# A change to a kernel

A Trainium2 kernel in Tile. Each change is traced through the code before it is run; then its result is given, and at the end why.

## The inputs

From the reference program:

~~~python
D_MODEL = 2048
BATCH = 1
SEQ = 256
DEPTH = 1
HEAD_DIM = 128
N_ATT_HEADS = D_MODEL // (2 * HEAD_DIM)
N_RET_HEADS = D_MODEL // (2 * HEAD_DIM)
D_ATT = N_ATT_HEADS * HEAD_DIM
D_RET = N_RET_HEADS * HEAD_DIM
D_MIX = D_ATT + D_RET
D_IN_PROJ = 3 * D_ATT + 4 * D_RET
DILATED_PATTERNS = ((128, 1), (512, 4), (2048, 16))
RET_CHUNK = 128
D_FF = -(-(8 * D_MODEL) // (3 * 256)) * 256
EPS = 1e-6
kernel_name = 'hybrid_dilated_attn_retention_block'
_drawn_inputs = setup_inputs
def setup_inputs(seed: int = 0) -> dict:
    key = jax.random.key(seed)
    ks = jax.random.split(key, 16)
    f32 = jnp.float32
    nrm = lambda k, shape, scale: jax.random.normal(k, shape, f32) * scale
    gain = lambda k, shape: 1.0 + 0.01 * jax.random.normal(k, shape, f32)
    base = np.log(-np.log(1.0 - 2.0 ** (-5.0 - np.arange(N_RET_HEADS)))).astype(np.float32)
    base = jnp.asarray(base)[None, :]
    return {
        'x': jax.random.normal(ks[0], (BATCH, SEQ, D_MODEL), f32),
        'norm_mix_w': gain(ks[1], (DEPTH, D_MODEL)),
        'w_in': nrm(ks[2], (DEPTH, D_MODEL, D_IN_PROJ), D_MODEL ** -0.5),
        'ret_decay_fwd': base + 0.05 * jax.random.normal(ks[3], (DEPTH, N_RET_HEADS), f32),
        'ret_decay_bwd': base + 0.05 * jax.random.normal(ks[4], (DEPTH, N_RET_HEADS), f32),
        'ret_norm_w': gain(ks[5], (DEPTH, D_RET)),
        'w_out': nrm(ks[6], (DEPTH, D_MIX, D_MODEL), D_MIX ** -0.5),
        'norm_ffn_w': gain(ks[7], (DEPTH, D_MODEL)),
        'w_gate': nrm(ks[8], (DEPTH, D_MODEL, D_FF), D_MODEL ** -0.5),
        'w_up': nrm(ks[9], (DEPTH, D_MODEL, D_FF), D_MODEL ** -0.5),
        'w_down': nrm(ks[10], (DEPTH, D_FF, D_MODEL), D_FF ** -0.5),
        'norm_final_w': gain(ks[11], (D_MODEL,)),
    }
def setup_inputs(seed=0):
    import zlib
    import numpy as np
    out = dict(_drawn_inputs(seed))
    spreads = {}
    factors = {'norm_mix_w': 5.845, 'ret_norm_w': 8.0, 'norm_ffn_w': 8.0, 'norm_final_w': 5.812}
    for name, (base, spread) in spreads.items():
        noise = np.random.default_rng([zlib.crc32(name.encode()), seed]).standard_normal(out[name].shape)
        drawn = base * np.exp(spread * noise) if base else spread * noise
        out[name] = __import__('jax').numpy.asarray(drawn.astype(out[name].dtype))
    for name, factor in factors.items():
        out[name] = (out[name] * factor).astype(out[name].dtype)
    return out
~~~

## The kernel

This version passes the check below.

~~~python
import math
from contextlib import ExitStack
import concourse.bass as bass
import concourse.tile as tile
from concourse import mybir
from concourse._compat import with_exitstack
from concourse.masks import make_identity
F32 = mybir.dt.float32
F32R = mybir.dt.float32r
AF = mybir.ActivationFunctionType
ALU = mybir.AluOpType
AX = mybir.AxisListType
P = 128
D = 2048
S = 256
DH = 128
NH = 8
FF = 5632
EPS = 1e-6
KT = D // P
NB = 512
SCALE = DH ** -0.5
NEG = -1e30
GROUPS = ((0, 4, 4), (4, 8, 4), (8, 11, 2))
INPUT = (((0, 0), (1, 0)), ((2, 0), (2, 1)), ((0, 1), (1, 1)), ((3, 0), (4, 0)), ((5, 0), (6, 0)), ((3, 1), (4, 1)), ((5, 1), (6, 1)))
KIND_IN = ("in0", "in1", "in2", "in2", "in_c", "in", "in2")
AHEAD = 3
MAIN = "1a 5a H 2a C T 3a C 6a C 7a 1b C 4a 5b C 2b 6b C 7b M C C 3b 4b"
ORDERS = {
    "in0": "C C C C N C C C C N C C C C C C C C",
    "in1": "1a 5a N C 2a C 6a C 7a 1b C 5b 3a C 6b 7b M C H 2b C T 4a C T 3b 4b",
    "in": "1a 5a H C 2a C T 3a C T C 6a C 7a M C C C 4a C C C C",
    "in2": "C 1a 5a H C 2a C T 3a C T C 6a C 7a M C C 4a C C C C",
    "in_c": "C H C T C T C C C C C C C C C C C C C",
    "out0": "1a 5a H C 2a T C 6a 7a M C 3a C 4a C C C C C C C C",
    "out1": "C 1a 5a 2a C 3a T C C 6a C 7a M C 4a C T C C C C C",
    "gu_first": "C 1a 5a C 2a T C C C T C 3a 6a C 7a C 4a M S C C C C",
    "main": MAIN,
    "short": "1a 5a H 2a C T 3a C 6a C 7a C M C 4a C C C",
    "final": "1a 5a 2a C 3a C 6a C 7a M C 4a K K K K Z",
}
def steps_of(kind):
    out, k = [], 4 * sum(w[0] == "1" for w in ORDERS[kind].split())
    for w in ORDERS[kind].split():
        if w in "CK":
            out.append((w, k))
            k += 1
        elif w[0].isdigit():
            out.append((int(w[0]), "ab".index(w[1])))
        else:
            out.append((w, 0))
    return out
def tiles_of(kind):
    out = []
    for what, n in steps_of(kind):
        if what in ("C", "K"):
            out.append(n)
        else:
            out += [(n, r, c) for r, c in {1: [(0, 0), (0, 1), (1, 1)], 2: [(1, 0)]}.get(what, [])]
    return out
def kinds_gu():
    out = []
    for lo, hi, _ in GROUPS:
        out.append(["gu_first" if fb == 0 else "main" for fb in range(lo, hi)])
    return out
def kinds_dn():
    return [["short", "final"] if s == 2 else ["main", "main"] for _, _, s in GROUPS]
@with_exitstack
def encoder_layer(ctx: ExitStack, tc: tile.TileContext, xT, x, gains, gain_f, decay, tab, bias, w_st, y):
    nc = tc.nc
    const = ctx.enter_context(tc.tile_pool(name="const", bufs=1))
    rawp = ctx.enter_context(tc.tile_pool(name="rawp", bufs=1))
    wsp = ctx.enter_context(tc.tile_pool(name="wsp", bufs=5))
    actp = ctx.enter_context(tc.tile_pool(name="actp", bufs=24))
    resp = ctx.enter_context(tc.tile_pool(name="resp", bufs=4))
    tmp = ctx.enter_context(tc.tile_pool(name="tmp", bufs=7))
    psm = ctx.enter_context(tc.tile_pool(name="banks", bufs=8, space=bass.MemoryType.PSUM))
    flat = "p f t -> p (f t)"
    homes = {"c": 4, "22": 3, "12": 2, "t": 1}
    def atile(name, home=None, dtype=F32R):
        if home:
            return rawp.tile([P, 2, 2, S], dtype, tag=f"raw{home}", name=name, bufs=homes[home])
        return actp.tile([P, 2, 2, S], dtype, tag="act", name=name)
    def ttile(name):
        return tmp.tile([P, 2, S], F32, tag="tmp", name=name)
    def ps1(name):
        return psm.tile([P, 2 * S], F32, tag="psm", name=name)
    def halves(ps):
        return ps.rearrange("p (i t) -> p i t", i=2)
    zero = actp.tile([P, NB], F32R, tag="act", name="zero")
    nc.gpsimd.memset(zero.bitcast(F32), 0.0)
    nw = const.tile([P, 2 * KT + NH], F32, name="nw")
    nc.scalar.dma_start(nw, gains)
    ident = const.tile([P, P], F32, name="ident")
    make_identity(nc, ident)
    eye = const.tile([P, P], F32R, name="eye")
    nc.scalar.activation(eye, ident, AF.Copy)
    mean_h = const.tile([P, 1], F32, name="mean_h")
    nc.gpsimd.memset(mean_h, 1.0 / DH)
    mhalf = const.tile([P, 4], F32, name="mhalf")
    nc.gpsimd.memset(mhalf, -0.5)
    rates = const.tile([P, 2 * NH], F32, name="rates")
    r1 = const.tile([P, 2], F32, name="r1")
    r2 = const.tile([P, 2], F32, name="r2")
    facs = const.tile([P, 4], F32, name="facs")
    sums_x, sums_h, sums_y = (const.tile([P, 2, 4], F32, name=f"sums_{n}") for n in "xhy")
    nc.scalar.activation(mhalf, mhalf, AF.Copy)
    queue, later, soon, slots, stream = {}, [], [], ([], []), []
    def ch(ins):
        ins = ins.ins
        if ins.engine in queue:
            tc.add_manual_dep(
                ins, queue[ins.engine].name,
                mybir.DependencyInfo(mybir.DependencyClass.NoSync, mybir.DependencyReason.DATA), reason="stream",
            )
        queue[ins.engine] = ins
    def copy(out, src, func=AF.Copy, **kw):
        ch(nc.scalar.activation(out, src, func, **kw))
    def tt(out, x, y, op):
        ch(nc.vector.tensor_tensor(out, x, y, op=op))
    def stt(out, x, s, y, op0, op1):
        ch(nc.vector.scalar_tensor_tensor(out, x, s, y, op0=op0, op1=op1))
    def halved(to, src):
        copy(to[:, :, 0, :], src)
        tt(to[:, :, 1, :], src, to[:, :, 0, :].bitcast(F32), ALU.subtract)
    def weighed(to, src, w):
        for f in range(2):
            copy(to[:, f, 0, :], src[:, f, :], scale=w[:, f:f + 1])
        for f in range(2):
            stt(to[:, f, 1, :], src[:, f, :], w[:, f:f + 1], to[:, f, 0, :].bitcast(F32), ALU.mult, ALU.subtract)
    def plus(out, other):
        if len(out.shape) == 3:
            out, other = (t.rearrange("p n c -> p (n c)") for t in (out, other))
        ch(nc.gpsimd.dma_start(out, other, accum_op=ALU.add))
    def pair_sums(t, name):
        s = ttile(f"s_{name}")
        a11, a21, a12, a22 = (t[:, f, i * P:(i + 1) * P] for f in range(2) for i in range(2))
        s5, s2, s3, s4 = (s[:, f, i * P:(i + 1) * P] for f in range(2) for i in range(2))
        a = atile(f"sa_{name}")
        def add():
            for out, p, q, op in ((s5, a22, a21, ALU.subtract), (s2, a11, s5, ALU.add),
                                  (s3, a11, a21, ALU.subtract), (s4, a12, s2, ALU.subtract)):
                tt(out, p, q, op)
        later.extend([add, lambda: halved(a, s)])
        return a
    def sums_of(parts, pairs, to):
        for p in pairs:
            t = ttile(f"whole{p}")
            def whole(p=p, t=t):
                tt(t, parts[p][:, :, 0].bitcast(F32), parts[p][:, :, 1].bitcast(F32), ALU.add)
            later.append(whole)
            to.append(pair_sums(t, f"again{p}"))
    def square(out, src, func=AF.Square, **kw):
        copy(out, src, func, **kw)
    def factor(f, sums):
        ch(nc.vector.tensor_reduce(f, sums, axis=AX.X, op=ALU.add))
        ch(nc.vector.tensor_scalar(f, f, 1.0 / D, EPS, op0=ALU.mult, op1=ALU.add))
        ch(nc.gpsimd.tensor_tensor(f, f, mhalf[:, :f.shape[1]], op=ALU.pow))
    tiles = iter([w_st[i] for i in range(w_st.shape[0])])
    class Block:
        def __init__(self, name, kind, a, sa, end, hooks=(), parts=None, opens=False, early=False):
            self.name, self.a, self.sa, self.end, self.hooks = name, a, sa, end, {k: list(v) for k, v in dict(hooks).items()}
            self.parts, self.opens, self.early = parts, opens, early
            self.banks, self.raws, self.begun, self.left, self.kept, self.share = {}, {}, set(), {}, [], {}
            self.steps = steps_of(kind)
            for what, n in self.steps:
                for r in {"C": (2, 3, 4, 8), "K": (2, 3), "Z": ()}.get(what, (what,) if isinstance(what, int) else ()):
                    self.left[r] = self.left.get(r, 0) + (3 if what in ("C", "K") else 6)
                if what == "K":
                    for r in (4, 8):
                        self.left[r] += 3
            stream.extend((self, what, n) for what, n in self.steps)
        def bank(self, r):
            if r not in self.banks:
                self.banks[r] = ps1(f"p{r}_{self.name}")
            return self.banks[r]
        def products(self, *rxw):
            for pairs in (((0, 0), (1, 0)), ((0, 1),)):
                for r, x, w in rxw:
                    for u, v in pairs:
                        self.left[r] -= 1
                        ch(nc.tensor.matmul(self.bank(r), x[u], w[v], start=r not in self.begun, stop=self.left[r] == 0))
                        self.begun.add(r)
        def done(self, *rs):
            for r in rs:
                if self.left[r] == 0:
                    i, n = {2: (0, 0), 3: (0, 1), 4: (1, 0), 8: (1, 1)}[r]
                    self.end(self, i, n, self.banks[r])
                    self.left[r] = -1
        def quarter(self, src, q):
            f, i = divmod(q, 2)
            return [src[:, f, u, i * P:(i + 1) * P] for u in range(2)]
        def raw(self, home):
            return rawp.tile([P, 2, NB], F32, tag=f"raw{home}", name=f"raw{home}_{self.name}", bufs=homes[home])
        def load(self, home):
            raw = self.raw(home)
            load = nc.sync.dma_start(raw, next(tiles).rearrange("p (n c) -> p n c", c=NB))
            if self.early:
                ch(load)
            return raw
        def halve(self, raw):
            ws = wsp.tile([P, 2, 2, NB], F32R, tag="ws", name=f"ws_{self.name}")
            halved(ws, raw)
            return ws
        def prepare(self, what, m):
            if self.opens and m == 0:
                raw, src = self.raw("c"), next(tiles)
                ws = wsp.tile([P, 2, 2, NB], F32R, tag="ws", name=f"ws_{self.name}")
                for n in range(2):
                    ch(nc.sync.dma_start(raw[:, n], src[:, n * NB:(n + 1) * NB]))
                fetch_x(1)
                part_x(0, 0)
                for n in range(2):
                    copy(ws[:, n, 0], raw[:, n])
                    tt(ws[:, n, 1], raw[:, n], ws[:, n, 0].bitcast(F32), ALU.subtract)
                return ws
            if self.opens:
                raw = self.load("c")
                if m % 2 == 0 and m < KT - 2:
                    fetch_x(m // 2 + 1)
                part_x(m // 2, m % 2)
                return self.halve(raw)
            if what == "C":
                return self.halve(self.load("c"))
            if what == "K":
                raw = self.load("c")
                out = []
                for n in range(2):
                    ws = actp.tile([P, 2, NB], F32R, tag="act", name=f"wl_{m}_{n}")
                    copy(ws[:, 0], raw[:, n])
                    tt(ws[:, 1], raw[:, n], ws[:, 0].bitcast(F32), ALU.subtract)
                    out.append(ws)
                return out
            if what == 1:
                r11, r12, r22 = (self.load(h) for h in ("c", "12", "22"))
                ws = self.halve(r11)
                t1 = self.raw("t")
                tt(t1, r11, r12, ALU.add)
                plus(r12, r22)
                for r, t in ((5, t1), (6, t1), (7, r12), (3, r22)):
                    self.raws[m, r] = t
                return ws
            if what == 2:
                self.raws[m, 2] = self.raws[m, 4] = self.load("22")
            ws = self.halve(self.raws[m, what])
            if what == 5:
                tt(self.raws[m, 5], self.raws[m, 5], self.raws[m, 3], ALU.add)
            elif what == 2:
                plus(self.raws[m, 2], self.raws[m, 6])
            return ws
        def classical(self, ws, k, i, n):
            return (2, 3, 4, 8)[2 * i + n], self.quarter(self.a[k // 2], 2 * (k % 2) + i), ws[n]
        def run(self, what, m, ws):
            if what == "M":
                self.mid()
            elif what == "C":
                ws = [[ws[:, q, v] for v in range(2)] for q in range(2)]
                each = [self.classical(ws, m, i, n) for i in range(2) for n in range(2)]
                if self.left[2] == 3:
                    for one in each:
                        self.products(one)
                else:
                    self.products(*each)
                self.done(2, 3, 4, 8)
            elif what == "K":
                self.kept.append((m, [[w[:, v] for v in range(2)] for w in ws]))
                self.products(*(self.classical(self.kept[-1][1], m, 0, n) for n in range(2)))
                self.done(2, 3)
            elif what == "Z":
                for n in range(2):
                    for k, w in self.kept:
                        self.products(self.classical(w, k, 1, n))
                    if n and self.parts == "last":
                        for u in range(2):
                            self.left[8] -= 1
                            ch(nc.tensor.matmul(self.bank(8), eye, self.residual[:, u, 0], start=False, stop=self.left[8] == 0))
                    self.done((4, 8)[n])
            elif isinstance(what, int):
                src, q = {1: (self.a, 0), 2: (self.a, 2), 3: (self.sa, 3), 4: (self.a, 3),
                          5: (self.sa, 0), 6: (self.sa, 1), 7: (self.sa, 2)}[what]
                self.products(*((what, self.quarter(src[2 * m + u], q), [ws[:, u, v] for v in range(2)]) for u in range(2)))
                if what in (2, 3, 4):
                    self.done(what)
            elif self.hooks.get(what):
                self.hooks[what].pop(0)()
        def mid(self):
            b = self.banks
            p1, u, w, z = (ttile(f"part{n}_{self.name}").rearrange(flat) for n in range(4))
            self.share = {(0, 0): p1, (1, 0): u, (0, 1): w, (1, 1): z}
            v = ttile(f"v_{self.name}").rearrange(flat)
            copy(p1, b[1])
            tt(v, p1, b[6], ALU.subtract)
            stt(w, b[5], -1.0, v, ALU.mult, ALU.subtract)
            tt(u, b[7], v, ALU.add)
            tt(z, w, b[7], ALU.subtract)
            if self.parts == "mid":
                self.add_parts()
            elif self.parts == "last":
                for i, n in ((1, 1), (0, 0), (0, 1), (1, 0)):
                    later.append(lambda o=ht[self.q + n][:, i], t=self.share[i, n]: tt(o, o, t, ALU.add))
                    if i == n == 1:
                        later.append(self.halve_residual)
                self.left[8] += 2
        def halve_residual(self):
            self.residual = actp.tile([P, 2, 1, NB], F32R, tag="act", name="residual")
            halved(self.residual.rearrange("p u n c -> p n u c"), ht[self.q + 1][:, 1:])
        def add_parts(self):
            for (i, n), t in self.share.items():
                plus(ht[self.q + n][:, i], t)
    def turned(t, p, name):
        pt = halves(ps1(f"pt_{name}{p}"))
        for f in range(2):
            for i in range(2):
                ch(nc.tensor.transpose(pt[:, f, i * P:(i + 1) * P], t(i)[:, (2 * p + f) * P:(2 * p + f + 1) * P], ident))
        return pt
    def turn(t, name, dst, w=None, sums=None, home=None):
        for p in range(2):
            pt = turned(t, p, name)
            a = atile(f"{name}_{p}", home)
            c = len(dst)
            dst.append(a)
            if sums is None:
                soon.append(lambda a=a, pt=pt, c=c: halved(a, pt) if w is None else weighed(a, pt, w[:, 2 * c:2 * c + 2]))
                continue
            o = ttile(f"o_{name}{p}")
            def take(a=a, pt=pt, c=c, o=o):
                if w is None:
                    copy(o, pt)
                else:
                    for f in range(2):
                        copy(o[:, f], pt[:, f], scale=w[:, 2 * c + f:2 * c + f + 1])
                halved(a, o)
            soon.append(take)
            sums.append(pair_sums(o, f"{name}_{p}"))
    def end_take(block, i, n, bank):
        if not block.kept:
            block.kept += [resp.tile([P, 2, NB], F32, tag="res", name=f"part{k}_{block.name}") for k in range(2)]
        block.share[i, n] = block.kept[i][:, n]
        copy(block.share[i, n], bank)
    def end_scaled(block, i, n, bank):
        r = r1[:, i:i + 1]
        if block.values:
            if (i, n) in block.share:
                end_share(block, i, n, bank)
                bank = block.share[i, n]
            if n == 1:
                if block.half not in g_r:
                    g_r[block.half] = resp.tile([P, 2, NB], F32, tag="res", name=f"g{block.half}")
                copy(g_r[block.half][:, i], bank, AF.Silu, scale=r)
                return
            v = atile(f"v_{i}_{block.name}").rearrange("p a b t -> p (a b t)").rearrange("p (u c) -> p u c", u=2)
            copy(v[:, 0], bank, scale=r)
            stt(v[:, 1], bank, r, v[:, 0].bitcast(F32), ALU.mult, ALU.subtract)
            v_r[i, block.half] = v
        else:
            block.share[i, n] = ttile(f"part{i}{n}_{block.name}").rearrange(flat)
            copy(block.share[i, n], bank, scale=r)
    def end_share(block, i, n, bank):
        tt(block.share[i, n], bank, block.share[i, n], ALU.add)
    xt, n1, n1_sums = {}, [], []
    def fetch_x(p):
        xt[p] = ttile(f"x_{p}")
        ch(nc.sync.dma_start(xt[p], xT[p]))
    def part_x(p, f):
        w = nw[:, 2 * p + f:2 * p + f + 1]
        if f == 0:
            n1.append(atile(f"n1_{p}"))
        copy(n1[p][:, f, 0], xt[p][:, f], scale=w)
        stt(n1[p][:, f, 1], xt[p][:, f], w, n1[p][:, f, 0].bitcast(F32), ALU.mult, ALU.subtract)
    def measure_x():
        got = []
        def fetch(q, i):
            got.append((q, i, ttile(f"xs{q}{i}").rearrange(flat)))
            ch(nc.sync.dma_start(got[-1][2], x[q][:, i]))
        def take():
            q, i, o = got.pop(0)
            square(o, o, accum_out=sums_x[:, i, q:q + 1])
        for n in range(11):
            later.append(lambda n=n: (n < 8 and fetch(*divmod(n, 2)), n > 2 and take()))
    q_a, k_a, q_r, k_r, v_a, v_r, g_r = [], [], [], [], {}, {}, {}
    mixed, mixed_sums = [None] * (KT // 2), []
    tables = []
    def load_tables():
        tables.append(resp.tile([P, 2, 2, S], F32, tag="res", name="tabs"))
        nc.sync.dma_start(tables[0], tab)
        nc.sync.dma_start(rates, decay.partition_broadcast(P))
        copy(rates, rates, AF.Exp)
    def scaled(block, *ns):
        for n in ns:
            for i in range(2):
                copy(block.share[i, n], block.share[i, n], scale=r1[:, i:i + 1])
    def values(block, n, dst, first):
        for i in range(2):
            v = actp.tile([P, 2, NB], F32R, tag="act", name=f"v{first}_{i}_{block.name}")
            t, r = block.share[i, n], r1[:, i:i + 1]
            copy(v[:, 0], t, scale=r)
            stt(v[:, 1], t, r, v[:, 0].bitcast(F32), ALU.mult, ALU.subtract)
            dst[i, first] = v
    def scores(q, k, f, name):
        ps = halves(ps1(f"ps_{name}"))
        for i in range(2):
            qh, ql = (q[:, f, u, i * P:(i + 1) * P] for u in range(2))
            for n, (a, b) in enumerate(((qh, k[:, f, 0, :]), (qh, k[:, f, 1, :]), (ql, k[:, f, 0, :]))):
                ch(nc.tensor.matmul(ps[:, i, :], a, b, start=n == 0, stop=n == 2))
        return ps
    def mix_values(v, j, pp, name):
        ps = halves(ps1(f"ps_{name}"))
        for f, p in enumerate(pp):
            c = (2 * j + f) % 4 * P
            for i in range(2):
                vh, vl = (v[i, j // 2][:, u, c:c + P] for u in range(2))
                for n, (a, b) in enumerate(((vh, p[:, i, 0, :]), (vh, p[:, i, 1, :]), (vl, p[:, i, 0, :]))):
                    ch(nc.tensor.matmul(ps[:, f, :], a, b, start=i + n == 0, stop=i == 1 and n == 2))
        return ps
    def attention(j):
        s, st, pp, ps, o = {}, {}, [None] * 2, {}, []
        def fetch(f):
            if f == 0:
                s[2] = resp.tile([P, 2, 2, S], F32, tag="res", name=f"s{j}")
            s[f] = s[2][:, f]
            ch(nc.gpsimd.dma_start(s[f], bias[2 * j + f]))
        def score(f):
            ps[f] = scores(q_a[j], k_a[j], f, f"sa{2 * j + f}")
        def top(f):
            stt(s[f], ps[f], SCALE, s[f], ALU.mult, ALU.add)
            st[f] = tmp.tile([P, 6], F32, tag="st", name=f"st{2 * j + f}", bufs=4)
            ch(nc.vector.tensor_reduce(st[f][:, 0:2], s[f], axis=AX.X, op=ALU.max, negate=True))
        def expo(f):
            for i in range(2):
                copy(s[f][:, i, :], s[f][:, i, :], AF.Exp, bias=st[f][:, i:i + 1], accum_out=st[f][:, 2 + i:3 + i])
        def norm(f):
            ch(nc.vector.reciprocal(st[f][:, 4:6], st[f][:, 2:4]))
            for i in range(2):
                ch(nc.vector.tensor_scalar(s[f][:, i, :], s[f][:, i, :], st[f][:, 4 + i:5 + i], None, op0=ALU.mult))
        def turn_p(f):
            ps[f] = halves(ps1(f"pt{2 * j + f}"))
            for i in range(2):
                for u in range(2):
                    ch(nc.tensor.transpose(ps[f][:, i, u * P:(u + 1) * P], s[f][:, u, i * P:(i + 1) * P], ident))
        def parts(f):
            pp[f] = atile(f"p{2 * j + f}")
            halved(pp[f], ps[f])
        def mix():
            ps[2] = mix_values(v_a, j, pp, f"oa{j}")
        def take():
            o.append(ttile(f"om{j}"))
            copy(o[0], ps[2])
            mixed[j] = atile(f"ma{j}")
            halved(mixed[j], o[0])
            if j < 2:
                mixed_sums.append(pair_sums(o[0], f"ma{j}"))
        return [([(fetch, 0), (fetch, 1)], []), ([], []), ([], [(score, 0)]), ([(top, 0)], [(score, 1)]), ([(expo, 0), (top, 1)], []),
                ([(norm, 0), (expo, 1)], []), ([(norm, 1)], [(turn_p, 0)]), ([(parts, 0)], [(turn_p, 1)]),
                ([(parts, 1)], []), ([], [(mix,)]), ([(take,)], [])]
    kept = {}
    def retention_scores(j):
        d, ps = [None] * 3, [None] * 2
        kept[j] = [None] * 2
        def decays(f):
            h = 2 * j + f
            if f == 0:
                d[2] = atile(f"d{j}", (("t", "22")[j % 2] if (4, 6)[j // 2] in plain else None), F32)
            d[f] = d[2][:, f]
            copy(d[f], tables[0][:, 0], scale=rates[:, h:h + 1])
            stt(d[f], tables[0][:, 1], rates[:, NH + h:NH + h + 1], d[f], ALU.mult, ALU.add)
        def expo(f):
            copy(d[f], d[f], AF.Exp)
        def score(f):
            ps[f] = scores(k_r[j], q_r[j], f, f"sr{2 * j + f}")
        def weigh(f):
            stt(d[f], ps[f], SCALE, d[f], ALU.mult, ALU.mult)
        def parts(f):
            kept[j][f] = atile(f"r{2 * j + f}")
            halved(kept[j][f], d[f])
        return [([(decays, 0)], []), ([(expo, 0), (decays, 1)], [(score, 0)]), ([(weigh, 0), (expo, 1)], [(score, 1)]),
                ([(parts, 0), (weigh, 1)], []), ([(parts, 1)], [])]
    def retention_mix(j):
        t = {}
        def mix():
            t["ps"] = mix_values(v_r, j, kept[j], f"or{j}")
        def take():
            t["o"], sq = ttile(f"ort{j}"), ttile(f"orq{j}")
            copy(t["o"], t["ps"])
            square(sq, t["ps"])
            t["sq"] = sq.rearrange(flat)
        def measure():
            t["pm"] = ps1(f"pm_r{j}")
            for n in range(4):
                ch(nc.tensor.matmul(t["pm"][:, n:n + 1], t["sq"][:, n * P:(n + 1) * P], mean_h, start=True, stop=True))
        def root():
            t["c"] = tmp.tile([P, 4], F32, tag="ms", name=f"ms_r{j}", bufs=2)
            ch(nc.vector.tensor_scalar(t["c"], t["pm"][:, :4], EPS, None, op0=ALU.add))
            ch(nc.gpsimd.tensor_tensor(t["c"], t["c"], mhalf, op=ALU.pow))
        def fold():
            c = t["c"].rearrange("p (f i) -> p f i", i=2)
            for i in range(2):
                g = gate(i)[:, 2 * (j % 2) * P:(2 * (j % 2) + 2) * P].rearrange("p (f c) -> p f c", f=2)
                tt(g, g, c[:, :, i:i + 1].to_broadcast([P, 2, P]), ALU.mult)
        def gate(i):
            return g_r[j // 2][:, i]
        def turn_g():
            t["pg"] = turned(gate, j % 2, f"g{j}_")
        def weigh():
            o = t["o"]
            for f in range(2):
                w = nw[:, 2 * KT + 2 * j + f:2 * KT + 2 * j + f + 1]
                stt(o[:, f], t["pg"][:, f], w, o[:, f], ALU.mult, ALU.mult)
            mixed[NH // 2 + j] = atile(f"mr{j}")
            halved(mixed[NH // 2 + j], o)
        return [([], [(mix,)]), ([(take,)], []), ([], [(measure,)]), ([(root,)], []), ([(fold,)], [(turn_g,)]), ([(weigh,)], [])]
    def side_by_side(line, apart, *chains):
        for n in range(max(apart * k + len(c) for k, c in enumerate(chains))):
            here = [c[n - apart * k] for k, c in enumerate(chains) if 0 <= n - apart * k < len(c)]
            slots[line].append(tuple([step for c in here for step in c[e]] for e in range(2)))
    def slot(line, open_banks):
        if not line:
            return
        own, pe = line[0]
        while own:
            step, *args = own.pop(0)
            step(*args)
        if pe and not open_banks:
            return
        for step, *args in pe:
            step(*args)
        line.pop(0)
    def many(*steps):
        def run():
            for step, *args in steps:
                step(*args)
        return run
    plain = [b for b, kind in enumerate(KIND_IN) if "1a" not in ORDERS[kind]]
    prev = None
    for b, sections in enumerate(INPUT + ((None, None),)):
        hooks = {}
        if b == 0:
            fetch_x(0)
            hooks = {"N": [many((sums_of, n1, range(2), n1_sums)), many((sums_of, n1, range(2, 4), n1_sums))]}
        else:
            (sec, half), _ = INPUT[b - 1]
            if sec in (0, 3):
                q, k = (q_a, k_a) if sec == 0 else (q_r, k_r)
                more = {1: [], 3: [(side_by_side, 0, 5, attention(2), attention(3))],
                        4: [(load_tables,), (side_by_side, 1, 3, retention_scores(0), retention_scores(1))],
                        6: [(side_by_side, 1, 3, retention_scores(2), retention_scores(3))]}[b]
                hooks = {"H": [many(*([(factor, r1, sums_x)] if b == 1 else []), *([(scaled, prev, 0, 1)] if b == 1 or "1a" in ORDERS[KIND_IN[b - 1]] else []))],
                         "T": [many((turn, lambda i, c=prev: c.share[i, 0], f"q{b}", q, None, None, "12" if sec and b in plain else None)),
                               many((turn, lambda i, c=prev: c.share[i, 1], f"k{b}", k, None, None, "22" if sec and b in plain else None), *more)]}
                if b == 1:
                    hooks["N"] = [measure_x]
            elif sec == 2:
                hooks = {"H": [many((later.append, lambda c=prev: values(c, 0, v_a, 0)),
                                    (later.append, lambda c=prev: values(c, 1, v_a, 1)),
                                    (side_by_side, 0, 5, attention(0), attention(1)))]}
            else:
                hooks = {"H": [many()], "T": [many((side_by_side, 1, 1, retention_mix(2 * half), retention_mix(2 * half + 1)))]}
        if sections[0] is not None:
            end = end_take if b == 0 else end_share if "1a" in ORDERS[KIND_IN[b]] and sections[0][0] != 5 else end_scaled
            prev = Block(f"in{b}", KIND_IN[b], n1, n1_sums, end, hooks,
                         opens=b == 0, early=b < 3)
            (sec, prev.half), _ = sections
            prev.values = sec == 5
    into_out = hooks
    ht = []
    n2, n2_sums = [], []
    def load_residual(*js):
        for j in js:
            ht.append(resp.tile([P, 2, NB], F32, tag="res", name=f"ht{j}"))
            nc.sync.dma_start(ht[j], x[j])
    def square_ht(sums, q, i):
        square(ttile(f"q{q}_{i}").rearrange(flat), ht[q][:, i], accum_out=sums[:, i, q:q + 1])
    def end_out(block, i, n, bank):
        o = ht[block.q + n][:, i]
        tt(o, bank, o, ALU.add)
        if not block.squares:
            later.extend([lambda: None] * 3)
        block.squares += 1
        later.append(lambda: square_ht(sums_h, block.q + n, i))
        if block.q + block.squares == 6:
            later.append(lambda: factor(r2, sums_h))
    def turn_n2(j):
        turn(lambda i: ht[j][:, i], f"n2_{j}", n2, nw[:, KT:2 * KT], n2_sums if j == 0 else None)
    for nb in range(2):
        if nb == 0:
            hooks = dict(into_out)
            hooks["H"] = [many((hooks["H"][0],), (load_residual, 0, 1))]
        else:
            hooks = {"T": [many((turn_n2, 0), (load_residual, 2, 3)), many((turn_n2, 1))]}
        b = Block(f"o{nb}", f"out{nb}", mixed, mixed_sums, end_out, hooks, parts="mid")
        b.q, b.squares = 2 * nb, 0
    def gate(block):
        for i in range(2):
            g = block.share[i, 0]
            copy(g, g, AF.Silu, scale=r2[:, i:i + 1])
        for i in range(2):
            g = block.share[i, 0]
            stt(g, block.share[i, 1], r2[:, i:i + 1], g, ALU.mult, ALU.mult)
    gl = []
    def load_gain():
        for i in range(2):
            t = actp.tile([P, 2, NB], F32, tag="act", name=f"gl{i}")
            nc.sync.dma_start(
                t, gain_f[i * 2 * NB:(i + 1) * 2 * NB].partition_broadcast(P).rearrange("p (n c) -> p n c", c=NB)
            )
            gl.append(t)
    def end_dn(block, i, n, bank):
        k = block.q + n
        o = ht[k][:, i]
        if not (block.parts == "last" and i == n == 1):
            tt(o, bank, o, ALU.add)
            bank = o
        block.ended += 1
        if not block.last:
            if block.ended == 4:
                block.add_parts()
            return
        def measure():
            square(ttile(f"q{k}_{i}").rearrange(flat), bank, accum_out=sums_y[:, i, k:k + 1])
        if k < 2:
            later.append(measure)
            later.append(lambda: tt(o, o, gl[0][:, k], ALU.mult))
            return
        measure()
        if k == 2:
            block.first = bank
            return
        part, f = facs[:, i:i + 1], facs[:, 2 + i:3 + i]
        ch(nc.vector.tensor_reduce(part, sums_y[:, i, :3], axis=AX.X, op=ALU.add))
        ch(nc.vector.tensor_scalar(part, part, EPS * D, None, op0=ALU.add))
        ch(nc.vector.tensor_scalar(f, sums_y[:, i, 3:], part, 1.0 / D, op0=ALU.add, op1=ALU.mult))
        ch(nc.gpsimd.tensor_tensor(f, f, mhalf[:, :1], op=ALU.pow))
        pieces = [(0, NB // 2), (NB // 2, NB)], [(0, NB)]
        for k in range(2):
            for lo, hi in pieces[k]:
                o = ht[k][:, i, lo:hi]
                copy(o, o, scale=f)
                nc.scalar.dma_start(y[i][:, k * NB + lo:k * NB + hi], o)
                o = ht[2 + k][:, i, lo:hi]
                stt(o, (block.first, bank)[k][:, lo:hi], f, gl[1][:, k, lo:hi], ALU.mult, ALU.mult)
                nc.sync.dma_start(y[i][:, (2 + k) * NB + lo:(2 + k) * NB + hi], o)
    for g, (lo, hi, s) in enumerate(GROUPS):
        h2, s2 = [], []
        hooks = {}
        for fb, kind in zip(range(lo, hi), kinds_gu()[g]):
            if fb == 0:
                hooks = {"T": [lambda: turn_n2(2), lambda: turn_n2(3)], "S": [lambda: sums_of(n2, range(2, 4), n2_sums)]}
            b = Block(f"gu{fb}", kind, n2, n2_sums, end_share, hooks)
            def turn_h(b=b, h2=h2, s2=s2, keep=2 * (fb - lo) < s, fb=fb):
                turn(lambda i: b.share[i, 0], f"h2_{fb}", h2, sums=s2 if keep else None)
            hooks = {"H": [lambda b=b: gate(b)], "T": [turn_h]}
        last = g == len(GROUPS) - 1
        for nb, kind in enumerate(kinds_dn()[g]):
            if last and nb == 0:
                hooks["H"] = [lambda h=hooks["H"][0]: (h(), load_gain())]
            b = Block(f"d{g}_{nb}", kind, h2, s2, end_dn, hooks, "last" if last and nb else "mid" if last else "end")
            b.q, b.last, b.ended = 2 * nb, last, 0
            hooks = {}
    work = [i for i, (_, what, _) in enumerate(stream) if what in ("C", "K") or isinstance(what, int)]
    ready, done = {}, 0
    for i, (b, what, m) in enumerate(stream):
        done += i in work
        for k in work[:done + AHEAD]:
            if k >= i and k not in ready:
                c, w, n = stream[k]
                ready[k] = c.prepare(w, n)
        if i == 0:
            for n in range(8):
                ch(nc.tensor.matmul(b.bank(2), zero[:, :P], zero, start=n == 0, stop=False))
            b.begun.add(2)
        due, soon[:] = soon[:], []
        b.run(what, m, ready.get(i))
        if i not in work:
            soon[:0] = due
            continue
        for step in due:
            step()
        if later:
            later.pop(0)()
        if what == "C" or b.share:
            coming = [w for c, w, _ in stream[i + 1:i + 5] if c is b]
            for line in slots:
                slot(line, 6 not in coming and "M" not in coming and coming)
    assert not later and not soon and not any(slots)
def _bias(np):
    t = np.arange(S)[:, None]
    s = np.arange(S)[None, :]
    away = np.abs(t - s)
    count = (away <= 64).astype(np.int64) + (away % 4 == 0) + (away % 16 == 0)
    lnc = np.where(count > 0, np.log(np.maximum(count, 1)), NEG).astype(np.float32)
    full = np.stack([lnc - np.float32(2.0 ** -(h + 1)) * away.astype(np.float32) for h in range(NH)])
    return np.ascontiguousarray(full.reshape(NH, 2, P, S).transpose(0, 2, 1, 3))
def _tables(np):
    t = np.arange(S)[:, None]
    s = np.arange(S)[None, :]
    full = np.stack([-np.maximum(s - t, 0), -np.maximum(t - s, 0)]).astype(np.float32)
    return np.ascontiguousarray(full.reshape(2, 2, P, S).transpose(2, 0, 1, 3))
def kernel(**inputs):
    import numpy as np
    import concourse.bacc as bacc
    from concourse.bass_utils import run_bass_kernel_spmd as run
    def by_feature(w):
        return np.ascontiguousarray(w.reshape(-1, P).T)
    g = {k: np.asarray(v) for k, v in inputs.items()}
    w_st = []
    def stream(kind, w):
        for key in tiles_of(kind):
            if isinstance(key, tuple):
                m, r, c = key
                w_st.append(w[2 * m:2 * m + 2, r, :, c].transpose(1, 0, 2))
            else:
                w_st.append(w[key // 2, key % 2])
    w_in = g["w_in"][0].reshape(-1, 2, P, 7, 2, NB)
    for b, sections in enumerate(INPUT):
        stream(KIND_IN[b], np.stack([w_in[:, :, :, sec, half] for sec, half in sections], 3))
    out = g["w_out"][0].reshape(-1, 2, P, 2, 2, NB)
    for nb in range(2):
        stream(f"out{nb}", out[:, :, :, nb])
    gate_up = np.stack([g[n][0].reshape(-1, 2, P, FF // NB, NB) for n in ("w_gate", "w_up")], 4)
    down = g["w_down"][0].reshape(-1, 2, P, 2, 2, NB)
    for (lo, hi, _), gus, dns in zip(GROUPS, kinds_gu(), kinds_dn()):
        for fb, kind in zip(range(lo, hi), gus):
            stream(kind, gate_up[:, :, :, fb])
        for nb, kind in enumerate(dns):
            stream(kind, down[2 * lo:2 * hi, :, :, nb])
    arrays = {
        "xT": np.ascontiguousarray(g["x"][0].T.reshape(KT // 2, 2, P, S).transpose(0, 2, 1, 3)),
        "x": np.ascontiguousarray(g["x"][0].reshape(2, P, 4, NB).transpose(2, 1, 0, 3)),
        "gains": np.concatenate([by_feature(g[n][0]) for n in ("norm_mix_w", "norm_ffn_w", "ret_norm_w")], 1),
        "gain_f": g["norm_final_w"],
        "decay": np.concatenate([g["ret_decay_fwd"][0], g["ret_decay_bwd"][0]]),
        "tab": _tables(np),
        "bias": _bias(np),
        "w_st": np.stack(w_st).reshape(-1, P, 2 * NB),
    }
    nc = bacc.Bacc("TRN2", target_bir_lowering=False, num_devices=1)
    args = [nc.dram_tensor(f"in_{k}", a.shape, F32, kind="ExternalInput").ap() for k, a in arrays.items()]
    out = nc.dram_tensor("out_y", (2, P, D), F32, kind="ExternalOutput").ap()
    with tile.TileContext(nc) as tc:
        encoder_layer(tc, *args, out)
    r = run(nc, [{f"in_{k}": a for k, a in arrays.items()}], core_ids=[0])
    return r.results[0]["out_y"].reshape(1, S, D)
~~~

## The check

Each version is built for the chip and then run in the instruction-level simulator with its race detector on. The run must end, and the outputs must be finite and agree with the reference within bounds. A version can fail by a data race, a semaphore race, a deadlock, NaN or inf, wrong values, a read of memory that it has not written, or a refusal by the build. The simulator fills memory that was never written with NaN and refuses most reads of bytes that still belong to an earlier tile. Tile gives a tile its slot at its first write; tiles of one tag take their slots in the order in which the code first writes them, while other ready work may be reordered; a deadlock over slots is found when the kernel is built. The race detector takes semaphore waits and drains, with what follows from them, as order. Queue order serves between TensorE's matmuls and transposes, except in the row-tile case below; on another engine it does not order a compute instruction's write after an earlier compute instruction's read, whatever the distance. It also counts as data races, when nothing orders them, two engines on one PSUM bank and 32-partition quadrant, reads included; two matmuls from different row tiles of one tiling mode into one bank and quadrant; and two Pool instructions in which different Q7 cores both read or both write the same 16 partitions, the cores being counted from each operand's start partition. A wait on an engine's compute instruction covers its earlier compute instructions. Most reads of SBUF or PSUM bytes last written under another tensor's name are refused, padding included.

## Change 1, to the kernel above

~~~diff
--- before.py
+++ after.py
@@ -23,7 +23,7 @@
 NEG = -1e30
 GROUPS = ((0, 4, 4), (4, 8, 4), (8, 11, 2))
 INPUT = (((0, 0), (1, 0)), ((2, 0), (2, 1)), ((0, 1), (1, 1)), ((3, 0), (4, 0)), ((5, 0), (6, 0)), ((3, 1), (4, 1)), ((5, 1), (6, 1)))
-KIND_IN = ("in0", "in1", "in2", "in2", "in_c", "in", "in2")
+KIND_IN = ("in0", "in1", "in2", "in2", "in2", "in", "in2")
 AHEAD = 3
 MAIN = "1a 5a H 2a C T 3a C 6a C 7a 1b C 4a 5b C 2b 6b C 7b M C C 3b 4b"
 ORDERS = {
~~~

### Trace

1. The diff has one hunk. `KIND_IN[4]` goes from "in_c" to "in2", so block in4 (sections 5 and 6, half 0) runs the seven-product order instead of 16 plain C steps. This touches the host stream through `tiles_of`, `plain` (from [0, 4] to [0]), the raw tags "12"/"22"/"t", the "act" homes of q4, k4, d0 and d1, the four `share` tiles in "tmp", and the timing of both `slots` lines.

2. Does the host stream still match? Both sides use `steps_of(KIND_IN[b])`: one 1a gives k from 4 and twelve C steps reach k = 15. `INPUT[4]` stacks two sections, as in6 does. It matches.

3. Does the ending suit the new kind? Section 5 keeps `end_scaled`; with `(i, n) in block.share` it first calls `end_share`. The hooks are one H and two T, and in2 has H, T, T. The arithmetic closes.

4. Slot timing. in2 indices: 0 C, 1 1a, 2 5a, 3 H, 4 C, 5 2a, 6 C, 7 T, 8 3a, 9 C, 10 T, 11 C, 12 6a, 13 C, 14 7a, 15 M, 16–17 C, 18 4a, 19–22 C. Slots are called at 0, 4, 6, 9, 11, 13, 16–22; TensorE steps are refused at 9, 11, 13 (6 or M coming) and 22 (`coming` empty).
Attention(0, 1), entries n0–n15, starts in in2 block 2: n0 at 4, n1 at 6, n2 at 16, n7 at 21, n8's own part at 22. In block 3: n8 at 0, n9 at 4, n10 at 6, n11 at 16, n15 at 20. Attention(2, 3), queued at T 10, follows: m0 at 21, m1 at 22.
Block 4 now: m2 at 0, m3 at 4, m4 at 6, m5 at 9, m6 at 16, m7 at 17, m8 at 18, m9 at 19, m10 at 20, m11 at 21, m12's own part at 22. Under in_c, 14 of the C calls carried m2 to m15.
Line 1, retention_scores(0, 1), is queued at T 10: r0 at 11, r1 at 16, r2 at 17, through r7 at 22.

5. Do the other pools hold? PSUM: six banks plus two transposes before 6a, four open plus at most four after M. "tmp": four shares plus om2. "resp": s3, tabs and g0 at the end. These close on counts of at most 8, 5 and 3 against 8, 7 and 4.

6. Does "act" (24 slots) hold? At block 4's start: n1 8, n1_sums 0 and 1 (2 and 3 end with in1's 1b group), q_a and k_a for j = 2, 3: 4, second v_a pair 2, ma0 and ma1 2, their sums 2. That is 20.
At 4, score(1) of j = 2 frees two: 18. Homes are now None, so q4 adds two (20), k4 two (22) and d0 one at 11 (23). At 17, p4 makes 24, then the r2 scores free q4_0 and k4_0: 22. At 18, p5 (23), j = 3 scores free two (21), kept r0 and d1 (23). At 19, mix j = 2 frees p4 and p5 (21), r1 enters (22), d0 leaves (21). At 20, ma2 (22), and the last r scores free q4_1 and k4_1 (20). At 21, r2 (21).

7. Index 22. `b.run` comes before the slots: `end_scaled` writes `v_0_in4` and `v_1_in4`: 23. Line 0's m12 runs `parts(0)` of attention(3): p6, 24. Line 1's r7 then runs `parts(1)`, first writing r3: a 25th tile.

8. Can any of the 24 be freed first? Holders: n1 8, n1_sums 2, v_a 2, ma0–ma2 3, mixed_sums 2, r0–r2 3, d1, v_r 2, p6. d1's last reader is r3's own `halved`. p6 and v_a wait for mix j = 3, which needs p7, a later "act" write than r3. r0–r2 and v_r wait for retention_mix in block 5. n1 and its sums serve blocks 5 and 6, whose weights are halved by ScalarE copies chained after r3 by `ch`. The mixed tiles wait for the out blocks. Nothing is freeable.

9. Is the count too strict, given that in6 has the same r7 timing? There, by index 22, n1[0], n1[1] and n1_sums have met their last use in the input blocks, so room exists. In block 4 they are needed again. The old kind put q4 and k4 in raw tags, d0 and d1 in "t" and "22", and finished attention inside the block.

10. Weighed: values and PSUM close, while the "act" tag needs 25 of 24 slots in a closed cycle. The forecast is a slot deadlock reported at build.

Verdict before the run: it deadlocks (chance of passing: 6 in 100).

### Result

The version deadlocked.

~~~text
DeadlockException: Deadlock detected!
Tile raw12_o0_2924 (needed by I-2925, InstDMACopy from kernel.py::197) is waiting for a slot of tag 'raw12' of pool 'rawp' (bufs=2); all of that tag's slots are held by raw12_in5_2096, raw12_in6_2556.
Tile raw22_in6_2624 (needed by I-2625, InstDMACopy from kernel.py::197) is waiting for a slot of tag 'raw22' of pool 'rawp' (bufs=3); all of that tag's slots are held by raw22_in5_2098, raw22_in5_2201, raw22_in6_2558.
Tile rawc_in5_2322 (needed by I-2323, InstDMACopy from kernel.py::197) is waiting for a slot of tag 'rawc' of pool 'rawp' (bufs=4); all of that tag's slots are held by rawc_in5_2214, rawc_in5_2250, rawc_in5_2261, rawc_in5_2290.
Tile r3_2198 (needed by I-2199, InstActivation from kernel.py::118) is waiting for a slot of tag 'act' of pool 'actp' (bufs=24); all of that tag's slots are held by d1_2043, ma0_1378, ma1_1629, ma2_2120, n1_0_107, n1_1_125, n1_2_166, n1_3_207, n1_4_255, n1_5_302, n1_6_354, n1_7_396, p6_2195, r0_2039, r1_2081, r2_2161, sa_again0_227, sa_again1_230, sa_ma0_1382, sa_ma1_1633, v1_0_in1_963, v1_1_in1_966, v_0_in4_2183, v_1_in4_2190.
If the tiles on a line above must be live at the same time, raise bufs= for their tag or give some of them another tag.
  line 738, in kernel: with tile.TileContext(nc) as tc:
~~~

## Trying a fix

Steps 7 and 8 found it: `r3_2198` is the 25th tile on tag 'act' (bufs=24), with `d1_2043` and `p6_2195` among its holders. Freeing d1 alone leaves `p7` next without a slot. Spare slots of "t", "22" and "12" can take `d0`, `d1` and `p7`.

~~~diff
--- before.py
+++ after.py
@@ -439,5 +439,5 @@
                     ch(nc.tensor.transpose(ps[f][:, i, u * P:(u + 1) * P], s[f][:, u, i * P:(i + 1) * P], ident))
         def parts(f):
-            pp[f] = atile(f"p{2 * j + f}")
+            pp[f] = atile(f"p{2 * j + f}", "12" if 2 * j + f == 7 else None)
             halved(pp[f], ps[f])
         def mix():
@@ -460,5 +460,5 @@
             h = 2 * j + f
             if f == 0:
-                d[2] = atile(f"d{j}", (("t", "22")[j % 2] if (4, 6)[j // 2] in plain else None), F32)
+                d[2] = atile(f"d{j}", (("t", "22")[j % 2] if j < 2 else None), F32)
             d[f] = d[2][:, f]
             copy(d[f], tables[0][:, 0], scale=rates[:, h:h + 1])
~~~

With `d1` outside, `r3` is the 24th "act" tile; `p7` uses "12", and no "act" write follows before attention(3) mixes. In "t", `d0` ends at index 19, before block 5 prepares its 1a at 20. In "22", `d1` and two block 5 loads make three. In "12", `p7` sits beside one load. The risk is the full "act" tag, or a later pool conflict the first hid; the counts favour a pass. Chance of passing: 86 in 100.

The patched version passed the check.

The run confirms a build without a slot deadlock and a passing check; the patched version was not run on a chip. It cures the fault: `d0`, `d1` and `p7` leave "act", and the seven-product order of block 4 stays. It gives up spare raw slots, whose reuse adds waits between tiles of one slot. Neither hunk was tested alone, so the forecast that `p7` would stick after `d1` moves is a count, not a result.

## Why change 1 failed

Tile gives a slot at the first write, and the first writes of one tag follow the code, as the check states. A tile that finds its tag full is therefore stuck when the release of each holder needs that tile or a later tile of the same tag.

Before the change, "in_c" gave block 4 enough C calls to finish attention inside the block, before its last C step writes the `v_r` tiles, and its place in `plain` kept q4, k4, d0 and d1 in raw tags.

On a chip. The build stops while the instructions are being ordered, so no program exists and nothing reaches a chip.

The trace in hindsight. The forecast of a slot deadlock was right, and by the true cause. Steps 6 to 8 decided it.

One step overstates. Step 8 says of blocks 5 and 6 "whose weights are halved by ScalarE copies chained after r3". With `AHEAD = 3` the first three weight tiles of in5 are prepared before r3: raw12_in5_2096 and raw22_in5_2098 precede r3_2198. The conclusion stands, because n1 is needed by later products of in5 and in6 too.

The patched version bears on step 9: q4 and k4 still take "act" slots, since 4 is not in `plain`, and attention(3) still ends in block 5, yet it passes.

To carry over. When a block's step order is changed in a kernel that hands out side work per step, recount which entries each slots call can still run, then list the live tiles of the shared tag at each first write, and, where the tag is full, ask whether every holder's release needs that write or a later one of the same tag.
